# Decoder stack: SwiGLU blocks, a gated-linear-attention mixer, a compressed-key attention mixer

A Trainium2 kernel in Tile, and a series of changes to it. Each change is traced through the code, then its result is given.

A `Stream` loads weight units on the sync queue into three `wr` slots and splits each, except the `w1` units and `gr`, into `wh` (ScalarE copy) and `wl` (VectorE, or GpSimd while `pool_lo` is set); `mm3` forms one product of split operands from three matmuls. `Norm` keeps the residual `h`, scaled by a gain, as `xh` and `xl` tiles and gathers the sum of squares for the next RMS norm. In `mixer1` one loop over `t` pipelines 32 units of (head pair `m`, half `hh`, branch `br`), three steps each: unit u has its `scores` at t = 3u to 3u + 2, and `out_head` finishes a head's output eight to ten steps after the `scores` of its second branch. The same loop projects the next queries and converts the next weights. Tile derives the semaphores from reads and writes in code order, and each tag's slots pass from tile to tile in the order of first writes.

## The inputs

The reference program's inputs, by name, type and shape:

~~~text
x: float32 [1, 512, 1024]
norm_ffn1: float32 [2, 1024]
ffn1_wg: float32 [2, 1024, 2816]
ffn1_wu: float32 [2, 1024, 2816]
ffn1_wd: float32 [2, 2816, 1024]
norm_mix: float32 [2, 1024]
norm_ffn2: float32 [2, 1024]
ffn2_wg: float32 [2, 1024, 2816]
ffn2_wu: float32 [2, 1024, 2816]
ffn2_wd: float32 [2, 2816, 1024]
a_w_in: float32 [1, 1024, 2064]
a_gate_w2: float32 [1, 16, 256]
a_gate_b: float32 [1, 256]
a_gla_norm: float32 [1, 128]
a_pool_w: float32 [1, 4, 128, 128]
a_pool_scale: float32 [1, 512]
a_w_out: float32 [1, 1024, 1024]
c_w_in: float32 [1, 1024, 1840]
c_cmp_pe: float32 [1, 32, 64]
c_cmpk_w1: float32 [1, 2048, 256]
c_cmpk_w2: float32 [1, 256, 64]
c_cmpv_w1: float32 [1, 2048, 256]
c_cmpv_w2: float32 [1, 256, 64]
c_w_out: float32 [1, 1024, 1024]
final_norm: float32 [1024]
~~~

## The kernel

This version passes the check below. Parts that the changes do not touch are left out, as marked.

~~~python
from contextlib import ExitStack
import concourse.bass as bass
import concourse.tile as tile
from concourse import mybir
F32 = mybir.dt.float32
F32R = mybir.dt.float32r
BF = mybir.dt.bfloat16
U32 = mybir.dt.uint32
AF = mybir.ActivationFunctionType
OP = mybir.AluOpType
AX = mybir.AxisListType
PSUM = bass.MemoryType.PSUM
T = 512
D = 1024
F = 2816
KB = D // 128
FB = F // 128
PARTS = (8, 7, 7)
EPS = 1e-6
C_GATEB, C_GLAN, C_POOLS, C_VANY, C_ROWM, C_PE, C_W2, C_RC = 56, 58, 59, 63, 64, 66, 82, 338
N_VEC = 402
NRAW = 3
VPART = (0, 3, 6, 8)
def unit_shapes():
    out = []
    def ffn(j):
        f0 = 0
        for p, n in enumerate(PARTS):
            for f in range(f0, f0 + n):
                out.append((("g", j, f), 1024, True))
                out.append((("u", j, f), 1024, True))
            for d in range(KB):
                out.append((("d", j, p, d), n * 128, True))
            f0 += n
    ffn(0)
    out.append((("gr",), 128, True))
    for nm in ("k0", "k1", "q0", "q1"):
        out.append(((nm,), 1024, True))
    for i in range(4):
        out.append((("v", i), 1024, True))
    for i in (3, 2, 1, 0):
        out.append((("p", i), 1024, True))
    for i in range(4):
        out.append((("gg", i), 1024, True))
    for d in range(KB):
        out.append((("ao", d), 1024, True))
    ffn(1)
    ffn(2)
    for nm in ("kc", "vc"):
        out.append(((nm,), 1024, True))
    out.append((("ks",), 1024, True))
    for nx in (("w1", 0, 0), ("w1", 0, 1), ("kw",), ("w1", 0, 2), ("w1", 0, 3), ("qq", 0), ("w1", 1, 0), ("w1", 1, 1),
               ("vsw", 0), ("w1", 1, 2), ("w1", 1, 3), ("vsw", 1), ("vsw", 2)):
        n = 304 * (VPART[nx[1] + 1] - VPART[nx[1]]) if nx[0] == "vsw" else 1024
        out.append((nx, n, nx[0] != "w1"))
    for m in range(1, KB):
        out.append((("qq", m), 1024, True))
    for d in range(KB):
        out.append((("co", d), 1024, True))
    ffn(3)
    return out
def build(tc, a, stages=None):
    nc = tc.nc
    ctx = ExitStack()
    with ctx:
        _build(ctx, tc, nc, a, stages)
def _build(ctx, tc, nc, a, stages):
    if stages is None:
        stages = ("f0", "m0", "f1", "f2", "m1", "f3", "fin")
    pool = lambda name, bufs=1, **kw: tc.tile_pool(name=name, bufs=bufs, **kw)
    cst = ctx.enter_context(pool("cst"))
# ... lines 72 to 76 left out
    V, S, P, TE = nc.vector, nc.scalar, nc.gpsimd, nc.tensor
    f32 = lambda ap: ap.bitcast(F32)
    h = []
    for k in range(KB):
        t = res.tile([128, T], F32, name=f"h{k}")
        h.append(t)
    vec = cst.tile([128, N_VEC], F32, name="vec")
    ident = cst.tile([128, 128], F32, name="ident")
    ones = cst.tile([128, 128], F32, name="ones")
    mhalf = cst.tile([128, 4], F32, name="mhalf")
    V.memset(ones, 1.0)
    zero = cst.tile([128, 64], F32, name="zero")
    V.memset(zero, 0.0)
    V.memset(mhalf, -0.5)
    ones_r = cst.tile([128, 128], F32R, name="ones_r")
    V.tensor_copy(ones_r, ones)
    warm = cst.tile([1, 1], F32, name="warm")
    S.activation(warm, ones[0:1, 0:1], AF.Silu)
    units = [u for u in unit_shapes()]
    def used(key):
        if key[0] in ("g", "u", "d"):
            return f"f{key[1]}" in stages
        if key[0] in ("kc", "vc", "ks", "kw", "vsw", "w1", "qq", "co"):
            return "m1" in stages
        return "m0" in stages
# ... lines 102 to 106 left out
    class Stream:
        def __init__(self):
            self.i = self.nd = self.ncv = 0
            self.pool_lo = False
            self.raw, self.hi, self.lo = {}, {}, {}
        def dma_parts(self, parts):
            key, n, sp = units[sel[0]]
            t = wp.tile([128, 1024], F32, name="wr", bufs=NRAW)
            src = bass.AP(tensor=a["wts"].tensor, offset=a["wts"].offset + offs[sel[0]], ap=[[n, 128], [1, n]])
            self.raw[0] = t
            self.nd = 1
            for c in range(parts):
                c = slice(n * c // parts, n * (c + 1) // parts)
                nc.sync.dma_start(t[:, c], src[:, c])
                yield
        def dma(self, upto):
            while self.nd < min(upto, len(sel)):
                j = self.nd
                if j >= NRAW:
                    o = j - NRAW
                    if o >= (self.ncv if units[sel[o]][2] else self.i):
                        return
                key, n, sp = units[sel[j]]
                t = wp.tile([128, 1024], F32, name="wr", bufs=NRAW)
                src = bass.AP(tensor=a["wts"].tensor, offset=a["wts"].offset + offs[sel[j]],
                              ap=[[n, 128], [1, n]])
                nc.sync.dma_start(t[:, :n], src)
                self.raw[j] = t
                self.nd += 1
        def half(self, c0, w=512):
            j = self.ncv
            if j >= len(sel):
                return
            key, n, sp = units[sel[j]]
            if c0 + w >= 1024:
                self.ncv += 1
            if sp and c0 < n:
                if c0 == 0:
                    self.hi[j] = wp.tile([128, 1024], F32R, name="wh")
                    self.lo[j] = wp.tile([128, 1024], F32R, name="wl")
                hi, lo, c = self.hi[j], self.lo[j], slice(c0, min(c0 + w, n))
                if key[0] == "gr":
                    q = hi[:, 0:384].rearrange("p (a b) -> p a b", b=48)
                    r = self.raw[j][:, 0:128].rearrange("p (a b) -> p a b", b=16)
                    S.activation(q[:, :, 0:16], r, AF.Copy)
                    S.activation(q[:, :, 16:32], zero[:, None, 0:16].to_broadcast([128, 8, 16]), AF.Copy)
                    V.tensor_sub(q[:, :, 32:48], r, f32(q[:, :, 0:16]))
                    return
                S.activation(hi[:, c], self.raw[j][:, c], AF.Copy)
                if self.pool_lo:
                    P.tensor_tensor(lo[:, c], self.raw[j][:, c], f32(hi[:, c]), op=OP.subtract)
                else:
                    V.tensor_sub(lo[:, c], self.raw[j][:, c], f32(hi[:, c]))
        def conv(self, upto):
            while self.ncv < min(upto, len(sel)):
                self.half(0)
                self.half(512)
        def next(self, *key):
            j = self.i
            assert units[sel[j]][0] == key, (units[sel[j]][0], key)
            self.i += 1
            self.dma(j + 1)
            self.conv(j + 1)
            return self.hi.pop(j, None), self.lo.pop(j, None), self.raw.pop(j)
        def pump(self, ahead=2):
            self.dma(self.i + ahead)
            self.conv(self.i + ahead)
            self.dma(self.i + 5)
    W = Stream()
    class Norm:
        def __init__(self, gi):
            self.gi = gi
            self.xh, self.xl = [None] * KB, [None] * KB
            self.ssum = npl.tile([128, T], F32, name="ssum")
            self.n = 0
        def split(self, k):
            g = vec[:, self.gi * 8 + k:self.gi * 8 + k + 1]
            xh = xp.tile([128, T], F32R, name="xh")
            xl = xp.tile([128, T], F32R, name="xl")
            S.activation(xh, h[k], AF.Copy, scale=g)
            V.scalar_tensor_tensor(xl, h[k], g, f32(xh), op0=OP.mult, op1=OP.subtract)
            self.xh[k], self.xl[k] = xh, xl
        def square(self, k, eng=P):
            if self.n == 0:
                S.activation(self.ssum, h[k], AF.Square)
            else:
                sq = npl.tile([128, T], F32, name="sq", bufs=2)
                S.activation(sq, h[k], AF.Square)
                eng.tensor_tensor(self.ssum, self.ssum, sq, op=OP.add)
            self.n += 1
        def add(self, k):
            self.split(k)
            self.square(k)
        def add_final(self, k, c):
# ... lines 201 to 205 left out
            if c.start == 0:
                self.last = npl.tile([128, T], F32, name="sq", bufs=2)
                self.hg = npl.tile([128, T], F32, name="rstd")
# ... lines 209 to 211 left out
        def finish1(self, ps):
            self.rcol = rms_cols(self.ssum, 1.0 / D, ps)
            self.dg = rms_diag(self.rcol)
        def finish2(self, ps):
            self.rstd = rms_rows(self.dg, ps, npl, "rstd", 1)
            return self.rstd
    def rms_cols(ssum, scale, ps):
        for i in range(4):
            TE.matmul(ps[:, i:i + 1], ssum[:, i * 128:(i + 1) * 128], ones[:, 0:1], start=True, stop=True)
        var = npl.tile([128, 4], F32, name="var", bufs=2)
        V.tensor_scalar(var, ps[:, 0:4], scale, EPS, op0=OP.mult, op1=OP.add)
        rc = npl.tile([128, 4], F32, name="rc", bufs=2)
        P.tensor_tensor(rc, var, mhalf, op=OP.pow)
        return rc
    def rms_diag(rc):
        hi = npl.tile([128, T], F32R, name="dgh")
        lo = npl.tile([128, T], F32R, name="dgl")
        dg = npl.tile([128, T], F32, name="sq", bufs=2)
# ... lines 230 to 234 left out
    def rms_rows(dg, ps, pool_, name, bufs):
        TE.matmul(ps, ones_r, dg[0], start=True, stop=False)
        TE.matmul(ps, ones_r, dg[1], start=False, stop=True)
        t = pool_.tile([128, T], F32, name=name, bufs=bufs)
        S.activation(t, ps, AF.Copy)
        return t
    def mm3(out, wh, wl, xh, xl, first, last):
        TE.matmul(out, wh, xh, start=first, stop=False)
        TE.matmul(out, wh, xl, start=False, stop=False)
        TE.matmul(out, wl, xh, start=False, stop=last)
    def proj(out, w, nm, ncol=128, mid=None):
        hi, lo, _ = w
        for k in range(KB):
            if k == 6 and mid:
                mid()
            mm3(out, hi[:, k * ncol:(k + 1) * ncol], lo[:, k * ncol:(k + 1) * ncol],
                nm.xh[k], nm.xl[k], k == 0, k == KB - 1)
    def ffn(j, nm, nxt, split=True, first=False):
        with ExitStack() as c:
# ... lines 254 to 257 left out
            for p, n in enumerate(PARTS):
                ah, al = [], []
                wait = []
                def gate(pg):
                    t1 = wk.tile([128, T], F32, name="t1")
                    V.tensor_mul(t1, pg, nm.rstd)
                    sg = wk.tile([128, T], F32, name="sg")
                    S.activation(sg, t1, AF.Silu)
                    return sg
                def act(pu, sg):
                    t2 = wk.tile([128, T], F32, name="t2")
                    V.tensor_mul(t2, pu, nm.rstd)
                    av = wk.tile([128, T], F32, name="av")
                    V.tensor_mul(av, sg, t2)
                    ahi = ap_.tile([128, T], F32R, name="ahi")
                    alo = ap_.tile([128, T], F32R, name="alo")
# ... lines 274 to 277 left out
                def norm(step):
                    pn = ps.tile([128, T], F32, name="pn", bufs=1)
                    if step:
                        nm.finish2(pn)
                    else:
                        nm.finish1(pn)
                f1 = 1 if first else 0
                for f in range(f0, f0 + n):
                    pg = ps.tile([128, T], F32, name="pg")
# ... lines 287 to 291 left out
                    pu = ps.tile([128, T], F32, name="pu")
                    proj(pu, W.next("u", j, f), nm, mid=(lambda: norm(1)) if f == f1 else None)
                    wait.append((pg, pu, sg))
                    if f < f1:
# ... lines 296 to 298 left out
                        continue
                    for n_, (g_, u_, s_) in enumerate(wait):
                        s_ = s_ or gate(g_)
                        if n_ == 0:
# ... lines 303 to 306 left out
                for d in range(KB):
                    pd = ps.tile([128, T], F32, name="pd")
# ... lines 309 to 320 left out
    def mixer0(nm, nxt):
        with ExitStack() as c:
# ... lines 323 to 326 left out
            cmask = sb.tile([128, 128], F32, name="cmask")
            nc.sync.dma_start(cmask, a["gmask"])
            gw2 = sb.tile([48, 256], F32, name="gw2")
            nc.sync.dma_start(gw2, a["gw2"])
            one_c = sb.tile([128, 1], F32, name="one_c")
            V.memset(one_c, 1.0)
            smask = se.tile([128, T], F32, name="smask")
# ... lines 334 to 336 left out
            for i in range(4):
                t = sb.tile([128, T], F32, name=f"attT{i}")
                P.memset(t, 0.0)
                attT.append(t)
            def pj():
                return ps.tile([128, T], F32, name="pj", bufs=2)
            def at():
                return ps.tile([128, T], F32, name="at", bufs=2)
            pgr = ps.tile([128, T], F32, name="po", bufs=3)
# ... lines 346 to 357 left out
            grT = se.tile([48, T], F32, name="grT")
            V.tensor_mul(grT, pgr[0:48, :], rstd[0:48, :])
            kT, qT = [], []
            def evac(name, p, scale=None):
                t = se.tile([128, T], F32, name=name)
                if scale is None:
                    V.tensor_mul(t, p, rstd)
                else:
                    V.scalar_tensor_tensor(t, p, scale, rstd, op0=OP.mult, op1=OP.mult)
                return t
# ... lines 368 to 375 left out
            for b in range(2):
                pz = at()
                TE.matmul(pz, gw2[:, b * 128:(b + 1) * 128], grT, start=True, stop=True)
                z = sb.tile([128, T], F32, name="w", bufs=5)
                S.activation(z, pz, AF.Identity, bias=vec[:, C_GATEB + b:C_GATEB + b + 1])
                na = sb.tile([128, T], F32, name="w", bufs=5)
# ... lines 382 to 384 left out
            for b in range(2):
# ... lines 386 to 388 left out
                bt = se.tile([128, T], F32, name=f"bT{b}")
# ... lines 390 to 399 left out
            for b in range(2):
                e = sb.tile([128, T], F32, name="w", bufs=5)
                S.activation(e, bT[b], AF.Exp, scale=1.0 / 16)
                qd = sb.tile([128, T], F32, name=f"qd{b}")
                V.tensor_mul(qd, qT[b], e)
                e2 = sb.tile([128, T], F32, name="w", bufs=5)
                S.activation(e2, bT[b], AF.Exp, scale=-1.0 / 16)
                ki = sb.tile([128, T], F32, name=f"ki{b}")
                V.tensor_mul(ki, kT[b], e2)
                bv = bT[b].rearrange("p (c t) -> p c t", t=64)
                df = sb.tile([128, T], F32, name="w", bufs=5)
# ... lines 411 to 413 left out
                ke = se.tile([128, T], F32, name=f"ke{b}")
                V.tensor_mul(ke, kT[b], df)
                dc = sb.tile([128, 8], F32, name=f"dc{b}")
# ... lines 417 to 432 left out
            pv = [ps.tile([128, T], F32, name="po", bufs=3) for _ in range(3)] + [pj()]
# ... lines 434 to 445 left out
            for tb in range(4):
                t = sb.tile([128, T], F32, name=f"vt{tb}")
# ... lines 448 to 450 left out
            def kend_t():
                for b in range(2):
                    p = at()
                    for tb in range(4):
                        TE.transpose(p[:, tb * 128:(tb + 1) * 128], kend[b][:, tb * 128:(tb + 1) * 128], ident)
                    t = sb.tile([128, T], F32, name=f"kt{b}")
                    S.activation(t, p, AF.Copy)
                    ketok.append(t)
# ... lines 459 to 461 left out
            pwr = sb.tile([128, 512], F32, name="w", bufs=5)
            nc.sync.dma_start(pwr, a["poolw"])
            pwh = sl.tile([128, 512], F32R, name="pwh")
            pwl = sl.tile([128, 512], F32R, name="pwl")
# ... lines 466 to 468 left out
            for i in range(2):
                t = sl.tile([128, 16 + T], F32, name=f"pp{i}")
                P.memset(t[:, :16], 0.0)
                pp.append(t)
            wsum = [sl.tile([128, 16 + T], F32, name=f"wsum{i}") for i in range(4)]
# ... lines 474 to 476 left out
            def gproj(i):
                p = pj()
                proj(p, W.next("gg", i), nm)
                t = sb.tile([128, T], F32, name="w", bufs=5)
                V.tensor_mul(t, p, rstd)
                sg[i] = sl.tile([128, T], F32, name="sg", bufs=2)
                S.activation(sg[i], t, AF.Silu)
                W.pump()
# ... lines 485 to 498 left out
            def pmean(i):
                x, src = win[i]
                t = sb.tile([128, T], F32, name="w", bufs=5)
                V.scalar_tensor_tensor(t, src[:, 16:], 1.0 / (2 << i), x[:, 16:], op0=OP.mult, op1=OP.subtract)
                t2 = sb.tile([128, 16], F32, name="pd2", bufs=2)
                V.tensor_mul(t2, src[:, 16:32], vec[:, C_RC + 16 * i:C_RC + 16 * i + 16])
                V.tensor_sub(t[:, :16], t2, x[:, 16:32])
                ph = sl.tile([128, T], F32R, name="ph")
                pl = sl.tile([128, T], F32R, name="pl")
# ... lines 508 to 510 left out
            def pmat(i):
# ... lines 512 to 516 left out
                mh[4 + i] = sl.tile([128, T], F32R, name=f"mh{4 + i}")
                ml[4 + i] = sl.tile([128, T], F32R, name=f"ml{4 + i}")
# ... lines 519 to 521 left out
            def states(b):
                s = sb.tile([128, 7, 128], F32, name=f"S{b}")
# ... lines 524 to 540 left out
            def o_head(hd):
                b, r = divmod(hd, 2)
                p = ps.tile([128, T], F32, name="po", bufs=3)
# ... lines 544 to 551 left out
                sq = sl.tile([128, T], F32, name="osq")
                S.activation(sq, p, AF.Square)
                og[hd] = (p, sq)
            def o_sum(hd):
                og[hd] += (rms_cols(og[hd][1], 1.0 / 128, at()),)
            def o_diag(hd):
                og[hd] += (rms_diag(og[hd][2]),)
            def o_norm(hd):
                r_ = rms_rows(og[hd][3], ps.tile([128, T], F32, name="pn", bufs=1), sb, "w", 5)
                V.tensor_mul(attT[hd], og[hd][0], r_)
            def o_gate(*hds):
                for hd in hds:
                    t = attT[hd]
                    V.scalar_tensor_tensor(t, t, vec[:, C_GLAN:C_GLAN + 1], sg[hd], op0=OP.mult, op1=OP.mult)
                    mh[hd] = sl.tile([128, T], F32R, name=f"mh{hd}")
                    ml[hd] = sl.tile([128, T], F32R, name=f"ml{hd}")
# ... lines 568 to 606 left out
            o_gate(3)
            def out(d, pd, w, ks_):
                hi, lo, _ = w
                for k in ks_:
                    mm3(pd, hi[:, k * 128:(k + 1) * 128], lo[:, k * 128:(k + 1) * 128], mh[k], ml[k], k == 7, k == 3)
# ... lines 612 to 614 left out
            pds.append((pj(), W.next("ao", 1)))
            out(1, *pds[1], (7, 6, 5, 4, 0, 1, 2))
            for d in range(KB):
                if d < 2:
                    pd = pds[d][0]
                    out(d, *pds[d], (3,))
                else:
                    pd = pj()
                    out(d, pd, W.next("ao", d), (7, 6, 5, 4, 0, 1, 2, 3))
                V.tensor_add(h[d], pd, h[d])
                nxt.add(d)
                if d:
                    W.pump()
    def mixer1(nm, nxt):
        with ExitStack() as c:
            sb = c.enter_context(pool("m1s", 1, reuse_waits="tile"))
            kA, kB, VS, V3, KC, VC = {}, {}, {}, {}, {}, {}
            kcr, vcr = {}, {}
            gts = sb.tile([128, 4, 16, 3], F32, name="gts")
            identb = sb.tile([128, 128], BF, name="identb")
            V.tensor_copy(identb, ident)
            negb = sb.tile([128, 128], BF, name="negb")
            VSa = sb.tile([128, 4, 4, 192], F32R, name="VS")
            S.activation(VSa[:, :, :, 128:192].rearrange("p a b c -> p (a b) c"),
                         zero[:, None, :].to_broadcast([128, 16, 64]), AF.Copy)
            V3a = sb.tile([128, 4, 128], F32, name="V3")
            P.memset(V3a[:, :, 64:128], 0.0)
            for br in range(2):
                for g in range(2):
                    kA[br, g] = sb.tile([128, T], F32R, name=f"kA{br}{g}")
                    kB[br, g] = sb.tile([68, T], F32R, name=f"kB{br}{g}")
                    P.dma_start(kB[br, g][64:68, :], a["keyrows"])
                    VS[br, g], V3[br, g] = VSa[:, 2 * br + g], V3a[:, 2 * br + g]
            for g in range(2):
                KC[g] = sb.tile([128, 2, 32], F32, name=f"KC{g}")
                P.memset(KC[g], 0.0)
                for hh in range(2):
                    VC[g, hh] = sb.tile([128, 128], F32R, name=f"VC{g}{hh}")
            op_ = c.enter_context(pool("m1o", 1, reuse_waits="tile"))
            o = [op_.tile([128, T], F32, name=f"o{m}") for m in range(KB)]
            aq = c.enter_context(pool("m1u", 1, reuse_waits="tile"))
            qst, bias, qp = {}, {}, {}
            def qload(m):
                t = aq.tile([128, 4, 2, 32], F32, name="cb", bufs=2)
                nc.sync.dma_start(t, a["cbias"][m])
                bias[m] = t
                qb = []
                for hh in range(2):
                    b_ = aq.tile([68, T], F32R, name="qB", bufs=4)
                    P.dma_start(b_[64:68, :], a["qrows"][2 * m + hh])
                    qb.append(b_)
                qst[m] = [None, None, qb]
            def qproj(m, k, bank=None):
                if k == 0:
                    qp[m] = (bank or ps.tile([128, T], F32, name="X"), W.next("qq", m))
                p, (hi, lo, _) = qp[m]
                mm3(p, hi[:, k * 128:(k + 1) * 128], lo[:, k * 128:(k + 1) * 128], nm.xh[k], nm.xl[k],
                    k == 0, k == KB - 1)
            def qevac(m, step):
                if step == 0:
                    qf = aq.tile([128, T], F32, name="qf", bufs=2)
                    V.scalar_tensor_tensor(qf, qp.pop(m)[0], 0.125, nm.rstd, op0=OP.mult, op1=OP.mult)
                    qst[m][0], qst[m][1] = qf, []
                    return
                hh, step = divmod(step - 1, 3)
                r, r2 = slice(hh * 64, hh * 64 + 64), slice(64 - hh * 64, 128 - hh * 64)
                if step == 0:
                    qst[m][1].append(aq.tile([128, T], F32R, name="qA", bufs=3))
                    S.activation(qst[m][1][hh][r, :], qst[m][0][r, :], AF.Copy)
                    return
                t = qst[m][1][hh]
                if step == 1:
                    V.tensor_sub(t[r2, :], qst[m][0][r, :], f32(t[r, :]))
                elif hh:
                    P.tensor_copy(qst[m][2][hh][0:64, :], f32(t[r, :]))
                else:
                    S.activation(qst[m][2][hh][0:64, :], f32(t[r, :]), AF.Copy)
            pvs = {}
            def values(tb, part, bank=None):
                if part == 0:
                    pvs[tb] = bank or ps.tile([128, T], F32, name="O", bufs=2)
                p = pvs[tb]
                hi, lo, _ = vsw[part]
                for k in range(VPART[part], VPART[part + 1]):
                    c = slice((k - VPART[part]) * 304, (k - VPART[part] + 1) * 304)
                    xh, xl = nm.xh[k][:, tb * 128:(tb + 1) * 128], nm.xl[k][:, tb * 128:(tb + 1) * 128]
                    mm3(p[:, 0:304], xh, xl, hi[:, c], lo[:, c], k == 0, k == KB - 1)
            def values_out(tb):
                p, rc = pvs.pop(tb), rcol[:, tb:tb + 1]
                src = p[:, 0:256].rearrange("p (a b) -> p a b", b=64)
                S.activation(VSa[:, :, tb, 64:128], src, AF.Copy, scale=rc)
                S.activation(gts[:, tb].rearrange("p b c -> p (b c)"), p[:, 256:304], AF.Tanh,
                             scale=rhalf[:, tb:tb + 1])
                if tb == 3:
                    S.activation(V3a[:, :, 0:64], src, AF.Copy, scale=rc)
                V.scalar_tensor_tensor(VSa[:, :, tb, 0:64], src, rc, f32(VSa[:, :, tb, 64:128]),
                                       op0=OP.mult, op1=OP.subtract)
            with ExitStack() as c2:
                s2 = c2.enter_context(pool("m1t", 1, reuse_waits="tile"))
                ps = c2.enter_context(pool("m1p", 2, space=PSUM, reuse_waits="tile"))
                neg = s2.tile([128, 128], F32, name="neg")
                nc.sync.dma_start(neg, a["neg"])
                R, Z = {}, {}
                def pj():
                    return ps.tile([128, T], F32, name="pj", bufs=4)
                def pn():
                    return ps.tile([128, T], F32, name="pn", bufs=2)
                def relay(nmx, p):
                    r = s2.tile([128, 2, 32, 8], F32, name="R" + nmx)
                    for par in range(2):
                        for g in range(2):
                            view = lambda x: x[g * 64:(g + 1) * 64, :].rearrange(
                                "p (n r two) -> p n r two", r=8, two=2)[:, :, :, par]
                            V.tensor_mul(r[par * 64:(par + 1) * 64, g], view(p), view(rstd))
                    R[nmx] = r
                def windows(nmx):
                    z = s2.tile([128, 16, 2, 31], F32, name="Z" + nmx)
# ... lines 732 to 746 left out
                rhalf = s2.tile([128, 4], F32, name="rhalf")
# ... lines 748 to 754 left out
                def keys(br, key):
                    p = pj()
                    proj(p, W.next(key), nm)
                    W.pump(3)
                    kf = s2.tile([128, T], F32, name="kf", bufs=2)
                    V.tensor_mul(kf, p, rstd)
                    k2 = s2.tile([64, T], F32, name="k2", bufs=2)
                    V.tensor_mul(k2, p[64:128, :], rstd[64:128, :])
                    for g in range(2):
                        src = kf[0:64, :] if g == 0 else k2
                        S.activation(kA[br, g][0:64, :], src, AF.Copy)
                        S.activation(kA[br, g][64:128, :], src, AF.Copy)
                        V.tensor_sub(kB[br, g][0:64, :], src, f32(kA[br, g][0:64, :]))
                hid, hbank = [], {}
                def hidden(wi, nmx, i0):
                    if i0 == 0:
                        hbank[wi] = pn()
                    ph = hbank[wi]
                    for i in range(i0, i0 + 2):
                        _, _, raw = W.next("w1", wi, i)
                        for q in range(4):
                            kt = 4 * i + q
                            TE.matmul(ph[0:62, 0:256], Z[nmx][:, kt].rearrange("p a b -> p (a b)"),
                                      raw[:, q * 256:(q + 1) * 256], start=kt == 0, stop=kt == 15)
                        W.pump()
                def gelu(wi):
                    ph = hbank[wi]
                    x = s2.tile([62, 256], F32, name="gx", bufs=2)
                    V.tensor_copy(x, ph[0:62, 0:256])
                    u = aq.tile([62, 256], F32, name="gu", bufs=2)
                    V.tensor_mul(u, x, x)
                    V.tensor_scalar(u, u, 0.044715, 1.0, op0=OP.mult, op1=OP.add)
                    V.tensor_mul(u, u, x)
                    S.activation(u, u, AF.Tanh, scale=0.7978845608028654)
                    V.tensor_scalar(u, u, 1.0, 0.5, op0=OP.add, op1=OP.mult)
                    V.tensor_mul(u, u, x)
                    hid.append(u)
# ... lines 792 to 795 left out
                hidden(0, "k", 2)
                bank = pj()
                for k in range(KB):
                    qproj(0, k, bank)
                W.pump()
                gelu(0)
                for e in range(4):
# ... lines 803 to 805 left out
                for part in range(3):
                    vsw.append(W.next("vsw", part))
                    for tb in (3, 2, 1, 0) if part else range(4):
                        if part == 0:
# ... lines 810 to 814 left out
                    if part < 2:
                        W.pump()
                    if part == 0:
                        hidden(1, "v", 2)
                        for e in range(4, 7):
                            qevac(0, e)
                        gelu(1)
                V.tensor_scalar(gts, gts, 0.5, 0.5, op0=OP.mult, op1=OP.add)
                V.tensor_scalar(gts[:, 0, :, 0], gts[:, 0, :, 0], vec[:, C_VANY:C_VANY + 1], None, op0=OP.mult)
                warm = s2.tile([1, 1], F32, name="warm")
                S.activation(warm, zero[0:1, 0:1], AF.Exp)
            hk = aq.tile([128, 2, 64], F32, name="hk")
            hv = aq.tile([128, 2, 2, 4, 32], F32, name="hv")
            P.memset(hv, 0.0)
            def cmp_weights(i):
                pk = ps.tile([128, T], F32, name="T", bufs=2)
# ... lines 831 to 843 left out
                if i == 0:
# ... lines 845 to 850 left out
                    for g in range(2):
                        S.activation(KC[g][64:128, 1, 0:31], pk[0:64, g * 31:(g + 1) * 31], AF.Copy)
                    return
                g = i - 1
# ... lines 855 to 859 left out
                for hh in range(2):
                    S.activation(VC[g, hh][:, 0:64], pk[:, 0:64], AF.Copy, scale=rm[hh])
                for hh in range(2):
                    V.scalar_tensor_tensor(VC[g, hh][:, 64:128], pk[:, 0:64], rm[hh], f32(VC[g, hh][:, 0:64]),
                                           op0=OP.mult, op1=OP.subtract)
            ps = c.enter_context(pool("m1q", 1, space=PSUM, reuse_waits="tile"))
            att_ = c.enter_context(ExitStack())
            at_ = att_.enter_context(pool("m1a", 1, reuse_waits="tile"))
            OFF = (0, 128, 384, 768)
            JX = ((0, 1), (2,), (3,))
            Pt, St, Sb, PT, ob = {}, {}, {}, {}, {}
            def scores(u, x):
                m, hh, br = u
                g = m // 4
                qa, qb = qst[m][1][hh], qst[m][2][hh]
                bk = ps.tile([128, T], F32, name="S", bufs=3)
                def half(w, keys, start, stop):
                    for j in JX[x]:
                        c0 = 256 if j == 1 else 0
                        n = max(256, 128 * (j + 1))
                        TE.matmul(bk[:, c0:c0 + n], w[:, j * 128:(j + 1) * 128], keys[:, 0:n],
                                  start=start and j != 1, stop=stop, skip_group_check=True)
                        Sb[u, j] = bk[:, c0:c0 + (j + 1) * 128]
                half(qa, kA[br, g], True, False)
                if x == 0:
                    d_ = bk.rearrange("p (a b) -> p a b", b=128)[:, 0:4:3, :]
                    TE.matmul(d_, identb, negb[:, None, :].to_broadcast([128, 2, 128]), start=False, stop=False,
                              skip_group_check=True)
                else:
                    j = JX[x][0]
                    TE.matmul(bk[:, j * 128:(j + 1) * 128], identb, negb, start=False, stop=False,
                              skip_group_check=True)
                half(qb, kB[br, g], False, True)
            def rowmax(u, x):
                if x == 0:
                    St[u] = at_.tile([128, 16], F32, name="st", bufs=3)
                    Pt[u] = at_.tile([128, 1280], F32, name="P", bufs=3)
                for j in JX[x]:
                    V.tensor_reduce(St[u][:, j:j + 1], Sb[u, j], axis=AX.X, op=OP.max, negate=True)
            def exps(u, x):
                st = St[u]
                for j in JX[x]:
                    S.activation(Pt[u][:, OFF[j]:OFF[j] + 128 * (j + 1)], Sb.pop((u, j)), AF.Exp,
                                 bias=st[:, j:j + 1], accum_out=st[:, 4 + j:5 + j])
            def weigh(u):
                m, hh, br = u
                st, pt = St.pop(u), Pt[u]
                V.reciprocal(st[:, 8:12], st[:, 4:8])
                V.tensor_mul(st[:, 12:16], st[:, 8:12], gts[:, :, 2 * m + hh, 1 + br])
                for j in range(4):
                    x = pt[:, OFF[j]:OFF[j] + 128 * (j + 1)]
                    P.tensor_scalar(x, x, st[:, 12 + j:13 + j], 1.0, op0=OP.mult, op1=OP.mult)
            KX = ((0,), (1, 3), (2,))
            def transposes(u, x):
                pt = Pt[u]
                bk = ps.tile([128, T], F32, name="T", bufs=2)
# ... lines 916 to 923 left out
            def his(u, x):
                bk = PT[u, x]
                n = (512, 384, 256)[x]
                hi = at_.tile([128, n], F32R, name=f"PTh{x}")
                lo = at_.tile([128, n], F32R, name=f"PTl{x}")
                S.activation(hi, bk[:, 0:n], AF.Copy)
                p3 = None
                if x == 1:
                    p3 = at_.tile([128, 128], F32, name="PT3")
                    S.activation(p3, bk[:, 384:512], AF.Copy)
                PT[u, x] = (hi, lo, p3, bk[:, 0:n])
            def lows(u, x):
                hi, lo, _, src = PT[u, x]
                V.tensor_sub(lo, src, f32(hi))
            def pv(u, x):
# ... lines 939 to 941 left out
                if br == 0 and x == 0:
                    ob[m, hh] = ps.tile([128, T], F32, name="O", bufs=2)
# ... lines 944 to 953 left out
            def cmp_step(m, step):
                if step == 0:
                    p = ps.tile([128, T], F32, name="S", bufs=3)
                    for j in range(4):
                        TE.matmul(p[:, j * 64:(j + 1) * 64], qst[m][0][:, j * 128:(j + 1) * 128],
                                  KC[m // 4].rearrange("p a b -> p (a b)"), start=True, stop=True)
                    e = at_.tile([128, 8, 32], F32, name="ce", bufs=2)
                    st = at_.tile([128, 3, 8], F32, name="cst", bufs=2)
                    cm[m] = (e, st)
                    V.tensor_add(e, p[:, 0:256].rearrange("p (a b) -> p a b", b=32),
                                 bias[m].rearrange("p a h b -> p (a h) b"))
                elif step == 1:
                    e, st = cm[m]
                    V.tensor_reduce(st[:, 0], e, axis=AX.X, op=OP.max)
                    V.tensor_sub(e, e, st[:, 0][:, :, None].to_broadcast([128, 8, 32]))
                    S.activation(e, e, AF.Exp)
                elif step == 2:
                    e, st = cm[m]
                    V.tensor_reduce(st[:, 1], e, axis=AX.X, op=OP.add)
                    V.reciprocal(st[:, 2], st[:, 1])
                    V.tensor_mul(st[:, 1].rearrange("p (a b) -> p a b", b=2),
                                 st[:, 2].rearrange("p (a b) -> p a b", b=2), gts[:, :, 2 * m:2 * m + 2, 0])
                    P.tensor_tensor(e, e, st[:, 1][:, :, None].to_broadcast([128, 8, 32]), op=OP.mult)
                elif step == 3:
                    e, st = cm[m]
                    p = ps.tile([128, T], F32, name="S", bufs=3)
                    for j in range(4):
                        TE.transpose(p[0:64, j * 128:(j + 1) * 128],
                                     e[:, 2 * j:2 * j + 2].rearrange("p a b -> p (a b)"), ident)
                    cm[m] = p
                else:
                    p = cm[m]
                    t = at_.tile([128, T], F32R, name="PC")
                    S.activation(t[0:64, :], p[0:64, :], AF.Copy)
                    V.tensor_sub(t[64:128, :], p[0:64, :], f32(t[0:64, :]))
                    cm[m] = t
            oq = {}
            def out_head(m, hh, step):
                bk = ob[m, hh]
                if step == 0:
                    TE.matmul(bk, VC[m // 4, hh], cm[m], start=False, stop=True, skip_group_check=True)
                elif step == 1:
                    oq[m, hh] = at_.tile([64, T], F32, name="ox")
                    S.activation(oq[m, hh], bk[64:128, :], AF.Copy)
                else:
                    V.tensor_add(o[m][hh * 64:(hh + 1) * 64, :], bk[0:64, :], oq[m, hh])
            U = [(m, hh, br) for m in range(KB) for hh in range(2) for br in range(2)]
            NU = len(U)
            W.pool_lo = True
            at_t = lambda t: (U[t // 3], t % 3) if 0 <= t < 3 * NU else None
            QEV = ({8: 0, 9: 1, 10: 2, 12: 3, 14: 4, 16: 6, 17: 5}, {11: 0, 12: 1, 13: 2, 14: 3, 16: 4, 17: 6, 18: 5})
            CMP = {5: 0, 6: 1, 8: 2, 11: 3, 12: 4}
            for t in range(-3, 3 * NU + 11):
                m1, k2 = divmod(t + 3, 12)
                m1 += 1
                if at_t(t):
                    scores(*at_t(t))
                if m1 < KB:
                    kq = k2 - 3 if m1 == 1 else k2
                    if 0 <= kq < 8:
                        qproj(m1, kq)
                    if k2 == 4:
                        qload(m1)
                if at_t(t - 6):
                    transposes(*at_t(t - 6))
# ... lines 1019 to 1031 left out
                for lag in range(3):
                    if at_t(t - 8 - lag):
                        u, x = at_t(t - 8 - lag)
                        if x == 2 and u[2] == 1:
                            out_head(u[0], u[1], lag)
                for d in (0, 1):
                    if 1 <= m1 - d < KB and k2 + 12 * d in QEV[m1 - d == 1]:
                        qevac(m1 - d, QEV[m1 - d == 1][k2 + 12 * d])
                m, k3 = divmod(t, 12)
                for d in (0, 1):
                    if 0 <= m - d < KB and k3 + 12 * d in CMP:
                        cmp_step(m - d, CMP[k3 + 12 * d])
                if at_t(t - 1) and at_t(t - 1)[1] == 2:
                    weigh(at_t(t - 1)[0])
                if 0 <= m < KB - 1:
                    if k3 == (4 if m else 6):
                        W.dma(W.i + 2)
                        W.half(0)
                    if k3 == (7 if m else 8):
                        W.half(512)
                        W.dma(W.i + 5)
            W.pool_lo = False
            W.pump()
            att_.close()
            sp = c.enter_context(pool("m1x", 1, reuse_waits="tile"))
            oh, ol = [], []
            for m in range(KB):
                a_ = sp.tile([128, T], F32R, name=f"oh{m}")
                b_ = sp.tile([128, T], F32R, name=f"ol{m}")
                S.activation(a_, o[m], AF.Copy)
                V.tensor_sub(b_, o[m], f32(a_))
                oh.append(a_)
                ol.append(b_)
            for d in range(KB):
                pd = ps.tile([128, T], F32, name="T", bufs=2)
                hi, lo, _ = W.next("co", d)
                for k in range(KB):
                    mm3(pd, hi[:, k * 128:(k + 1) * 128], lo[:, k * 128:(k + 1) * 128], oh[k], ol[k],
                        k == 0, k == KB - 1)
                V.tensor_add(h[d], pd, h[d])
                nxt.add(d)
                W.pump()
    gains = {"f0": 0, "f1": 4, "m0": 2, "m1": 3, "f2": 1, "f3": 5, "fin": 6}
    nc.sync.dma_start(vec[:, 0:56], a["vec"][:, 0:56])
    first = W.dma_parts(4)
    for k in range(KB):
        nc.sync.dma_start(h[k], a["xt"][k])
        if k % 2 == 0:
            next(first, None)
    next(first, None)
    nc.gpsimd.dma_start(ident, a["ident"])
    nc.gpsimd.dma_start(vec[:, 56:N_VEC], a["vec"][:, 56:N_VEC])
    W.dma(3)
    nm = Norm(gains[stages[0]])
    for k in range(KB):
        if stages[0] != "fin":
            nm.split(k)
        if k % 2 == 0:
            W.half(128 * k, 256)
    W.pump()
    for k in range(4 if stages[0][0] == "f" else KB):
        nm.square(k, V)
    for i, s in enumerate(stages):
        if s == "fin":
            with ExitStack() as c:
                ps = c.enter_context(pool("zp", 8, space=PSUM, reuse_waits="tile"))
                ob_ = c.enter_context(pool("zo", 1, reuse_waits="tile"))
                bank = [ps.tile([128, T], F32, name="o") for _ in range(8)]
                bank[1], bank[6] = bank[6], bank[1]
                p = bank[7]
                def sums(x, first):
                    for tb in range(4):
                        TE.matmul(p[:, tb:tb + 1], x[:, tb * 128:(tb + 1) * 128], ones[:, 0:1],
                                  start=first and tb == 0, stop=not first, skip_group_check=True)
                def trans(k, tbs=range(4)):
                    for tb in tbs:
                        c0 = k % 4 * 128
                        TE.transpose(bank[tb + k // 4 * 4][:, c0:c0 + 128], h[k][:, tb * 128:(tb + 1) * 128], ident)
                sums(nm.ssum, True)
                h[KB - 1] = nm.hg
                trans(0)
                trans(1)
                sums(nm.last, False)
                for k in range(2, 4):
                    trans(k)
                var = npl.tile([128, 4], F32, name="var", bufs=2)
                V.tensor_scalar(var, p[:, 0:4], 1.0 / D, EPS, op0=OP.mult, op1=OP.add)
                rc = npl.tile([128, 4], F32, name="rc", bufs=2)
                P.tensor_tensor(rc, var, mhalf, op=OP.pow)
# ... lines 1121 to 1124 left out
                for n in range(8):
                    t = ob_.tile([128, T], F32, name=f"ot{n}")
# ... lines 1127 to 1148 left out
def layout(i):
    import numpy as np
    A = lambda n: np.asarray(i[n])
# ... lines 1152 to 1216 left out
    slopes = np.array([2.0 ** (-8.0 * (k + 1) / 16) for k in range(16)], dtype=f).reshape(8, 2).T.reshape(16)
    def split(v):
        b = v.astype(f).view(np.uint32)
        hi = (b & np.uint32(0xFFFFF000)).view(f)
        return hi, v.astype(f) - hi
# ... lines 1222 to 1240 left out
def kernel(**inputs):
# ... lines 1242 to 1246 left out
    for name, v in layout(inputs).items():
        v = np.ascontiguousarray(v)
        arrays[f"in_{name}_dram"] = v
        args[name] = nc.dram_tensor(f"in_{name}_dram", v.shape, mybir.dt.from_np(v.dtype), kind="ExternalInput").ap()
    args["out"] = nc.dram_tensor("out_0_dram", (T, D), F32, kind="ExternalOutput").ap()
# ... lines 1252 to 1257 left out
~~~

## The check

Each version is built for the chip and then run in the instruction-level simulator with its race detector on. The run must end, and the outputs must be finite and agree with the reference within bounds. A version can fail by a data race (a PSUM bank conflict among them), a semaphore race, a deadlock, NaN or inf, wrong values, a read of memory that it has not written, or a refusal by the build. The simulator fills memory that was never written with NaN and refuses most reads of bytes that still belong to an earlier tile. Tile gives a tile its slot at its first write; tiles of one tag take their slots in the order in which the code first writes them, while other ready work may be reordered; a deadlock over slots is found when the kernel is built.

## Change 1, to the kernel above

This one passes the check and is taken as given; a later change starts from it.

~~~diff
--- before.py
+++ after.py
@@ -1003,6 +1003,27 @@
             at_t = lambda t: (U[t // 3], t % 3) if 0 <= t < 3 * NU else None
             QEV = ({8: 0, 9: 1, 10: 2, 12: 3, 14: 4, 16: 6, 17: 5}, {11: 0, 12: 1, 13: 2, 14: 3, 16: 4, 17: 6, 18: 5})
             CMP = {5: 0, 6: 1, 8: 2, 11: 3, 12: 4}
+            oh, ol, pds = {}, {}, {}
+            def osplit(m, pool_, tags):
+                oh[m], ol[m] = (pool_.tile([128, T], F32R, name=n_, bufs=b_) for n_, b_ in tags)
+                S.activation(oh[m], o[m], AF.Copy)
+                V.tensor_sub(ol[m], o[m], f32(oh[m]))
+            def oproj(d, k0, k1):
+                if d not in pds:
+                    pds[d] = (ps.tile([128, T], F32, name="T" if d > 2 else "S" if d else "X",
+                                      bufs=2 if d > 2 else 3 if d else 1), W.next("co", d))
+                pd, (hi, lo, _) = pds[d]
+                for k in range(k0, k1):
+                    mm3(pd, hi[:, k * 128:(k + 1) * 128], lo[:, k * 128:(k + 1) * 128], oh[k], ol[k],
+                        k == 0, k == KB - 1)
+            FILL = [(78 + 3 * m, osplit, m, xp, (("xh", 8), ("xl", 8))) for m in range(4)]
+            FILL += [(92, osplit, 4, aq, (("qA", 3), ("qB", 4))), (95, osplit, 5, aq, (("qA", 3), ("qB", 4))),
+                     (98, osplit, 6, aq, (("qA", 3), ("qB", 4)))]
+            FILL += [(80, W.half, 0), (83, W.half, 512), (86, W.half, 0), (89, W.half, 512)]
+            FILL += [(88 + 2 * k, oproj, 0, k, k + 1) for k in range(4)]
+            FILL += [(97 + k, oproj, 0, 4 + k, 5 + k) for k in range(3)]
+            FILL += [(97 + k, oproj, 1, 2 * k, 2 * k + 2) for k in range(3)] + [(100, oproj, 1, 6, 7)]
+            FILL += [(101 + k, oproj, 2, 2 * k, 2 * k + 2) for k in range(3)] + [(104, oproj, 2, 6, 7)]
             for t in range(-3, 3 * NU + 11):
                 m1, k2 = divmod(t + 3, 12)
                 m1 += 1
~~~

## Change 2, on top of change 1

~~~diff
--- before.py
+++ after.py
@@ -21,6 +21,13 @@
 N_VEC = 402
 NRAW = 3
 VPART = (0, 3, 6, 8)
+OS = (84, 86, 87, 89, 90, 92, 97)
+HV = ((93, 0), (95, 512), (98, 0), (100, 512))
+OP_ = [(96, (0, 0, 2)), (97, (0, 2, 4)), (98, (0, 4, 6)), (99, (0, 6, 7)), (100, (1, 0, 2)), (101, (1, 2, 4)), (102, (1, 4, 6)), (103, (1, 6, 7))]
+ND = {}
+for _t, (_d, _a, _b) in OP_:
+    ND[_d] = _b
+NS = 8
 def unit_shapes():
     out = []
     def ffn(j):
@@ -660,7 +667,7 @@
                 bias[m] = t
                 qb = []
                 for hh in range(2):
-                    b_ = aq.tile([68, T], F32R, name="qB", bufs=4)
+                    b_ = aq.tile([128, T], F32R, name="qB", bufs=4)
                     P.dma_start(b_[64:68, :], a["qrows"][2 * m + hh])
                     qb.append(b_)
                 qst[m] = [None, None, qb]
@@ -889,7 +896,7 @@
                     j = JX[x][0]
                     TE.matmul(bk[:, j * 128:(j + 1) * 128], identb, negb, start=False, stop=False,
                               skip_group_check=True)
-                half(qb, kB[br, g], False, True)
+                half(qb[0:68, :], kB[br, g], False, True)
             def rowmax(u, x):
                 if x == 0:
                     St[u] = at_.tile([128, 16], F32, name="st", bufs=3)
@@ -1016,14 +1023,11 @@
                 for k in range(k0, k1):
                     mm3(pd, hi[:, k * 128:(k + 1) * 128], lo[:, k * 128:(k + 1) * 128], oh[k], ol[k],
                         k == 0, k == KB - 1)
-            FILL = [(78 + 3 * m, osplit, m, xp, (("xh", 8), ("xl", 8))) for m in range(4)]
-            FILL += [(92, osplit, 4, aq, (("qA", 3), ("qB", 4))), (95, osplit, 5, aq, (("qA", 3), ("qB", 4))),
-                     (98, osplit, 6, aq, (("qA", 3), ("qB", 4)))]
-            FILL += [(80, W.half, 0), (83, W.half, 512), (86, W.half, 0), (89, W.half, 512)]
-            FILL += [(88 + 2 * k, oproj, 0, k, k + 1) for k in range(4)]
-            FILL += [(97 + k, oproj, 0, 4 + k, 5 + k) for k in range(3)]
-            FILL += [(97 + k, oproj, 1, 2 * k, 2 * k + 2) for k in range(3)] + [(100, oproj, 1, 6, 7)]
-            FILL += [(101 + k, oproj, 2, 2 * k, 2 * k + 2) for k in range(3)] + [(104, oproj, 2, 6, 7)]
+            X_ = (xp, (("xh", 8), ("xl", 8)))
+            Q_ = (aq, (("qA", 3), ("qB", 4)))
+            FILL = [(t_, osplit, m, *(X_ if m < 4 else Q_)) for m, t_ in enumerate(OS)]
+            FILL += [(t_, W.half, c_) for t_, c_ in HV]
+            FILL += [(t_, oproj, *x_) for t_, x_ in OP_]
             for t in range(-3, 3 * NU + 11):
                 m1, k2 = divmod(t + 3, 12)
                 m1 += 1
@@ -1064,6 +1068,9 @@
                         cmp_step(m - d, CMP[k3 + 12 * d])
                 if at_t(t - 1) and at_t(t - 1)[1] == 2:
                     weigh(at_t(t - 1)[0])
+                for st_ in range(len(FILL)):
+                    if FILL[st_][0] == t:
+                        FILL[st_][1](*FILL[st_][2:])
                 if 0 <= m < KB - 1:
                     if k3 == (4 if m else 6):
                         W.dma(W.i + 2)
@@ -1072,26 +1079,18 @@
                         W.half(512)
                         W.dma(W.i + 5)
             W.pool_lo = False
-            W.pump()
             att_.close()
             sp = c.enter_context(pool("m1x", 1, reuse_waits="tile"))
-            oh, ol = [], []
-            for m in range(KB):
-                a_ = sp.tile([128, T], F32R, name=f"oh{m}")
-                b_ = sp.tile([128, T], F32R, name=f"ol{m}")
-                S.activation(a_, o[m], AF.Copy)
-                V.tensor_sub(b_, o[m], f32(a_))
-                oh.append(a_)
-                ol.append(b_)
+            osplit(KB - 1, sp, (("oh", 1), ("ol", 1)))
             for d in range(KB):
-                pd = ps.tile([128, T], F32, name="T", bufs=2)
-                hi, lo, _ = W.next("co", d)
-                for k in range(KB):
-                    mm3(pd, hi[:, k * 128:(k + 1) * 128], lo[:, k * 128:(k + 1) * 128], oh[k], ol[k],
-                        k == 0, k == KB - 1)
-                V.tensor_add(h[d], pd, h[d])
-                nxt.add(d)
-                W.pump()
+                oproj(d, ND.get(d, 0), KB)
+                V.tensor_add(h[d], pds.pop(d)[0], h[d])
+                nxt.square(d)
+                if d < NS:
+                    nxt.split(d)
+                W.pump(min(d + 1, 2))
+            for d in range(NS, KB):
+                nxt.split(d)
     gains = {"f0": 0, "f1": 4, "m0": 2, "m1": 3, "f2": 1, "f3": 5, "fin": 6}
     nc.sync.dma_start(vec[:, 0:56], a["vec"][:, 0:56])
     first = W.dma_parts(4)
~~~

The change runs the `FILL` calls inside the attention loop, moves most output splits and part of the projection there, widens `qB`, and splits for `nxt` inside the tail loop. Two things are to be checked: whether `nxt.split(4)` onward can get `xh` and `xl` slots while later `oproj` calls still read `oh[0]` to `oh[3]`, and whether each `osplit` follows the last write of its `o[m]`.

`("xh", 8)` gives the tag eight slots. `osplit(0)` to `osplit(3)` put `oh[0]` to `oh[3]` in four of them, and `nxt.split(0)` to `nxt.split(3)` fill the other four with tiles that the next block reads. The projection of every d reads `oh[0]` to `oh[3]`, so these stay held until `oproj(7, 0, 8)`. `NS = 8` places `nxt.split(4)` in iteration d = 4, with no slot free.

`out_head` last writes `o[m]` at t = 12m + 21, which is 93 for m = 6. `OS` runs from 84 to 97, and `osplit(KB - 1, ...)` follows the loop, so this place holds.

After `nxt.split(4)`, `W.pump(2)` converts `co` 6 with `S.activation(hi[:, c], ...)`. The kernel is built inside `tc.manual_schedule()`, where each engine issues its instructions in the order written, so this conversion stands behind the waiting split. The three `wr` slots hold `co` 6, `co` 7 and the first unit of `ffn(3)`; the next load waits as well. `oproj(6)` and `oproj(7)` lack their weights, `oh[0]` is never released, and the circle closes.

Verdict: it deadlocks.

Result: the version deadlocked.

~~~text
DeadlockException: Deadlock detected!
Tile wr_12729 (needed by I-12730, InstDMACopy from kernel.py::140) is waiting for a slot of tag 'wr' (without tag= or offset=, a tile's tag is its name) of pool 'wp' (bufs=3); all of that tag's slots are held by wr_12606, wr_12647, wr_12688.
Tile xh_12719 (needed by I-12721, InstActivation from kernel.py::193) is waiting for a slot of tag 'xh' (without tag= or offset=, a tile's tag is its name) of pool 'xp' (bufs=8); all of that tag's slots are held by xh_12125, xh_12173, xh_12204, xh_12254, xh_12581, xh_12596, xh_12637, xh_12678.
If the tiles on a line above must be live at the same time, raise bufs= for their tag or give some of them another tag.
  line 1272, in kernel: with tile.TileContext(nc) as tc:
~~~

## Change 3, to the kernel above

~~~diff
--- before.py
+++ after.py
@@ -1001,8 +1001,35 @@
             NU = len(U)
             W.pool_lo = True
             at_t = lambda t: (U[t // 3], t % 3) if 0 <= t < 3 * NU else None
-            QEV = ({8: 0, 9: 1, 10: 2, 12: 3, 14: 4, 16: 6, 17: 5}, {11: 0, 12: 1, 13: 2, 14: 3, 16: 4, 17: 6, 18: 5})
+            QEV = ({8: 0, 9: 1, 10: 2, 12: 3, 14: 4, 16: 6, 19: 5}, {11: 0, 12: 1, 13: 2, 14: 3, 16: 4, 17: 6, 18: 5})
+            QP = {1: {k + 3: (3 * k, 3 * k + 3) for k in range(8)}, 2: {k: (3 * k, 3 * k + 3) for k in range(8)}}
+            QP[3], n = {}, 0
+            for k, w in zip(range(-2, 8), (2, 2, 3, 2, 4, 2, 3, 2, 2, 2)):
+                QP[3][k] = n, n + w
+                n += w
             CMP = {5: 0, 6: 1, 8: 2, 11: 3, 12: 4}
+            oh, ol, pds = {}, {}, {}
+            def osplit(m, eng, pool_, *tags):
+                oh[m], ol[m] = (pool_.tile([128, T], F32R, name=n_, bufs=b_) for n_, b_ in tags)
+                S.activation(oh[m], o[m], AF.Copy)
+                eng.tensor_tensor(ol[m], o[m], f32(oh[m]), op=OP.subtract)
+            def oproj(d, k0, k1):
+                if k0 == 0:
+                    pds[d] = (ps.tile([128, T], F32, name="XST"[min(d, 2)], bufs=(1, 3, 2)[min(d, 2)]), W.next("co", d))
+                pd, (hi, lo, _) = pds[d]
+                for k in range(k0, k1):
+                    mm3(pd, hi[:, k * 128:(k + 1) * 128], lo[:, k * 128:(k + 1) * 128], oh[k], ol[k],
+                        k == 0, k == KB - 1)
+            begun = {0: 7, 1: 5}
+            FILL = {}
+            for m, t in enumerate((84, 84, 87, 89, 90, 92, 97)):
+                where = (xp, ("xh", 8), ("xl", 8)) if m < 4 else (aq, ("qA", 3), ("qB", 4))
+                FILL.setdefault(t, []).append((osplit, m, P if m < 6 else V, *where))
+            for n, t in enumerate((93, 95, 98, 98)):
+                FILL.setdefault(t, []).append((W.half, n % 2 * 512))
+            for n, t in enumerate((88, 90, 90, 94, 94, 96, 98, 103, 104, 104, 104, 106)):
+                d, k = divmod(n, begun[0])
+                FILL.setdefault(t, []).append((oproj, d, k, k + 1))
             for t in range(-3, 3 * NU + 11):
                 m1, k2 = divmod(t + 3, 12)
                 m1 += 1
~~~

The change moves `qevac` step 5 from 17 to 19 in the first `QEV` table and defines `QP`, `osplit`, `oproj`, `begun` and `FILL` without calling them. Two things are to be checked: whether step 5 still writes its rows of `qA` before `scores` reads that tile, and whether the new assignments to `n`, `k`, `w`, `m`, `t` and `d` leave every later use of those names intact.

With `m1, k2 = divmod(t + 3, 12)` and `m1 += 1`, a key κ of `QEV` falls at t = 12m + κ − 15. For m of 2 and above, step 0 writes `qf` at 12m − 7, and step 4 writes rows 64 to 127 of the second `qA` tile at 12m − 1. Step 5, `V.tensor_sub(t[r2, :], qst[m][0][r, :], f32(t[r, :]))`, now fills rows 0 to 63 at 12m + 4. `scores` first takes that tile for unit 4m + 2, at t = 12m + 6, so it finds both halves written. `cmp_step(m, 0)` reads `qf` at 12m + 5, so the later step does not prolong its slot.

The new lines assign `n`, `k`, `w`, `m`, `t` and `d` in the body of `mixer1`. The loop header rebinds `t`, `m, k3 = divmod(t, 12)` precedes each printed use of `m` there, and `for d in (0, 1)` rebinds `d`; the tail binds `m`, `d` and `k` in its own loops. `at_t`, `qproj`, `qevac`, `cmp_step` and `out_head` take such names as parameters. The tail also rebinds `oh` and `ol` as lists, so the rest of the emitted program is unchanged.

Verdict: it passes the check.

Result: the version passed the check.

## Change 4, on top of change 3

This one passes the check and is taken as given; later changes start from it.

~~~diff
--- before.py
+++ after.py
@@ -664,12 +664,14 @@
                     P.dma_start(b_[64:68, :], a["qrows"][2 * m + hh])
                     qb.append(b_)
                 qst[m] = [None, None, qb]
-            def qproj(m, k, bank=None):
-                if k == 0:
+            def qproj(m, n0, n1, bank=None):
+                if n0 == 0:
                     qp[m] = (bank or ps.tile([128, T], F32, name="X"), W.next("qq", m))
                 p, (hi, lo, _) = qp[m]
-                mm3(p, hi[:, k * 128:(k + 1) * 128], lo[:, k * 128:(k + 1) * 128], nm.xh[k], nm.xl[k],
-                    k == 0, k == KB - 1)
+                for n in range(n0, n1):
+                    k, i = divmod(n, 3)
+                    c = slice(k * 128, (k + 1) * 128)
+                    TE.matmul(p, (hi, hi, lo)[i][:, c], (nm.xh, nm.xl, nm.xh)[i][k], start=n == 0, stop=n == 3 * KB - 1)
             def qevac(m, step):
                 if step == 0:
                     qf = aq.tile([128, T], F32, name="qf", bufs=2)
@@ -796,7 +798,7 @@
                 hidden(0, "k", 2)
                 bank = pj()
                 for k in range(KB):
-                    qproj(0, k, bank)
+                    qproj(0, 3 * k, 3 * k + 3, bank)
                 W.pump()
                 gelu(0)
                 for e in range(4):
@@ -889,7 +891,7 @@
                     j = JX[x][0]
                     TE.matmul(bk[:, j * 128:(j + 1) * 128], identb, negb, start=False, stop=False,
                               skip_group_check=True)
-                half(qb, kB[br, g], False, True)
+                half(qb[0:68, :], kB[br, g], False, True)
             def rowmax(u, x):
                 if x == 0:
                     St[u] = at_.tile([128, 16], F32, name="st", bufs=3)
@@ -1035,10 +1037,10 @@
                 m1 += 1
                 if at_t(t):
                     scores(*at_t(t))
+                for m, k in ((m1, k2), (m1 + 1, k2 - 12)):
+                    if m < KB and k in QP[min(m, 3)]:
+                        qproj(m, *QP[min(m, 3)][k])
                 if m1 < KB:
-                    kq = k2 - 3 if m1 == 1 else k2
-                    if 0 <= kq < 8:
-                        qproj(m1, kq)
                     if k2 == 4:
                         qload(m1)
                 if at_t(t - 6):
@@ -1070,34 +1072,30 @@
                         cmp_step(m - d, CMP[k3 + 12 * d])
                 if at_t(t - 1) and at_t(t - 1)[1] == 2:
                     weigh(at_t(t - 1)[0])
+                for fn, *args in FILL.get(t, ()):
+                    fn(*args)
                 if 0 <= m < KB - 1:
-                    if k3 == (4 if m else 6):
+                    if k3 == (3 if m else 6):
                         W.dma(W.i + 2)
                         W.half(0)
-                    if k3 == (7 if m else 8):
+                    if k3 == (5 if m else 8):
                         W.half(512)
                         W.dma(W.i + 5)
             W.pool_lo = False
-            W.pump()
             att_.close()
             sp = c.enter_context(pool("m1x", 1, reuse_waits="tile"))
-            oh, ol = [], []
-            for m in range(KB):
-                a_ = sp.tile([128, T], F32R, name=f"oh{m}")
-                b_ = sp.tile([128, T], F32R, name=f"ol{m}")
-                S.activation(a_, o[m], AF.Copy)
-                V.tensor_sub(b_, o[m], f32(a_))
-                oh.append(a_)
-                ol.append(b_)
+            osplit(KB - 1, V, sp, ("oh", 1), ("ol", 1))
             for d in range(KB):
-                pd = ps.tile([128, T], F32, name="T", bufs=2)
-                hi, lo, _ = W.next("co", d)
-                for k in range(KB):
-                    mm3(pd, hi[:, k * 128:(k + 1) * 128], lo[:, k * 128:(k + 1) * 128], oh[k], ol[k],
-                        k == 0, k == KB - 1)
-                V.tensor_add(h[d], pd, h[d])
-                nxt.add(d)
-                W.pump()
+                oproj(d, begun.get(d, 0), KB)
+                V.tensor_add(h[d], pds.pop(d)[0], h[d])
+                nxt.square(d)
+                if d < 4:
+                    nxt.split(d)
+                if d < KB - 1:
+                    W.pump(min(d + 1, 2))
+            for d in range(4, KB):
+                nxt.split(d)
+            W.pump()
     gains = {"f0": 0, "f1": 4, "m0": 2, "m1": 3, "f2": 1, "f3": 5, "fin": 6}
     nc.sync.dma_start(vec[:, 0:56], a["vec"][:, 0:56])
     first = W.dma_parts(4)
~~~

## Change 5, on top of change 4

~~~diff
--- before.py
+++ after.py
@@ -660,7 +660,7 @@
                 bias[m] = t
                 qb = []
                 for hh in range(2):
-                    b_ = aq.tile([68, T], F32R, name="qB", bufs=4)
+                    b_ = aq.tile([128, T], F32R, name="qB", bufs=4)
                     P.dma_start(b_[64:68, :], a["qrows"][2 * m + hh])
                     qb.append(b_)
                 qst[m] = [None, None, qb]
~~~

The change allocates the `qB` tiles in `qload` with 128 partitions instead of 68, the shape that `osplit` uses for the same tag. Two things are to be checked: whether every read of a query tile in `qB` stays within rows 0 to 67, which the copy and the DMA write, and whether each `ol` tile takes its `qB` slot only after `scores` last reads the earlier tile.

A query tile is written in two places: `P.dma_start(b_[64:68, :], ...)` fills rows 64 to 67, and `qevac` steps 3 and 6 fill `[0:64, :]`. `scores` fetches it as `qb` and passes `qb[0:68, :]` to `half`, where `w[:, j * 128:(j + 1) * 128]` meets `kB` of 68 rows. The contraction stays at 68, and rows 68 to 127, which nothing writes, are never an operand.

`qB` has four slots, and 512 fp32 words make 2 KiB per partition in either shape. `qload(7)` runs at t = 73, after `scores` finished m = 5 at 71, so the slots then hold the pairs of m = 6 and m = 7. `scores` reads the two tiles of m = 6 up to t = 77 and 83, and those of m = 7 up to 89 and 95. `osplit` writes `ol[4]` at 90, `ol[5]` at 92 and `ol[6]` at 97. The first two take the slots of m = 6 and the third takes that of m = 7, hh = 0, all read out by then. The `ol` tiles keep their slots through the tail, whose `oproj` calls read them, and no later query tile asks for the tag.

Verdict: it passes the check.

Result: the version passed the check.
